# Placement of the RG-LRU input copy into the padded convolution buffer within the vector engine's stream, relative to the rotary embeddings

A Trainium2 kernel in raw Bass, reviewed for correctness before it was run.

## The reference

~~~python
import jax, jax.numpy as jnp
from jax import lax
import numpy as np
D_MODEL = 1024
BATCH = 1
SEQ = 256
DEPTH = 2
MLA_HEADS = 6
MLA_NOPE = 64
MLA_ROPE = 32
MLA_V = 64
MLA_Q_RANK = 256
MLA_KV_RANK = 128
MLA_WIDTH = MLA_HEADS * MLA_V
LRU_WIDTH = 384
LRU_BLOCKS = 6
LRU_BLOCK = LRU_WIDTH // LRU_BLOCKS
LRU_C = 8.0
CONV_WIDTH = 4
CONV_PAD = (1, 2)
SWA_Q_HEADS = 4
SWA_KV_HEADS = 2
SWA_HEAD_DIM = 64
SWA_WINDOW = 128
SWA_WIDTH = SWA_Q_HEADS * SWA_HEAD_DIM
MIX_WIDTH = MLA_WIDTH + LRU_WIDTH + SWA_WIDTH
BLOCK_Q = 128
ROPE_THETA = 10000.0
EPS = 1e-6
NEG_BIG = -1e30
IN_SPLITS = (MLA_Q_RANK, MLA_KV_RANK, MLA_ROPE,
             SWA_WIDTH, SWA_KV_HEADS * SWA_HEAD_DIM, SWA_KV_HEADS * SWA_HEAD_DIM,
             LRU_WIDTH, LRU_WIDTH)
IN_WIDTH = 1696
PEER_HEADS = 8
PEER_NKEYS = 128
PEER_EXPERTS = PEER_NKEYS * PEER_NKEYS
PEER_DKEY = 256
PEER_TOPK = 16
PEER_CHUNK = 128
kernel_name = 'hybrid_mla_rglru_swa_peer_encoder'
def rmsnorm(x, g):
    xf = x.astype(jnp.float32)
    y = xf * lax.rsqrt(jnp.mean(xf * xf, axis=-1, keepdims=True) + EPS)
    return (y * g.astype(jnp.float32)).astype(x.dtype)
def rope(x, positions):
    d = x.shape[-1]
    inv = ROPE_THETA ** (-jnp.arange(0, d, 2, dtype=jnp.float32) / d)
    ang = positions.astype(jnp.float32)[..., None] * inv
    cos = jnp.cos(ang)[:, :, None, :]
    sin = jnp.sin(ang)[:, :, None, :]
    xf = x.astype(jnp.float32)
    x1, x2 = xf[..., : d // 2], xf[..., d // 2:]
    return jnp.concatenate([x1 * cos - x2 * sin, x2 * cos + x1 * sin], axis=-1).astype(x.dtype)
def mla_mixer(c_q, c_kv, k_rope, positions, q_norm, w_uq, kv_norm, w_ukv):
    B, S, _ = c_q.shape
    q = (rmsnorm(c_q, q_norm) @ w_uq).reshape(B, S, MLA_HEADS, MLA_NOPE + MLA_ROPE)
    q_nope = q[..., :MLA_NOPE]
    q_rope = rope(q[..., MLA_NOPE:], positions)
    kv = (rmsnorm(c_kv, kv_norm) @ w_ukv).reshape(B, S, MLA_HEADS, MLA_NOPE + MLA_V)
    k_nope, v = kv[..., :MLA_NOPE], kv[..., MLA_NOPE:]
    k_r = rope(k_rope[:, :, None, :], positions)[:, :, 0]
    scale = (MLA_NOPE + MLA_ROPE) ** -0.5
    nb = S // BLOCK_Q
    def to_blocks(t):
        return jnp.moveaxis(t.reshape(B, nb, BLOCK_Q, *t.shape[2:]), 1, 0)
    def attend(qb):
        qn, qr = qb
        s = (jnp.einsum('bqhd,bkhd->bhqk', qn, k_nope, preferred_element_type=jnp.float32)
             + jnp.einsum('bqhr,bkr->bhqk', qr, k_r, preferred_element_type=jnp.float32))
        p = jax.nn.softmax(s * scale, axis=-1)
        return jnp.einsum('bhqk,bkhd->bqhd', p.astype(v.dtype), v)
    o = lax.map(attend, (to_blocks(q_nope), to_blocks(q_rope)))
    return jnp.moveaxis(o, 0, 1).reshape(B, S, MLA_WIDTH)
def _lin_combine(left, right):
    a_l, b_l = left
    a_r, b_r = right
    return a_l * a_r, a_r * b_l + b_r
def rglru_mixer(x_branch, gate_branch, conv_w, conv_b, wa, ba, wx, bx, lam):
    B, S, _ = x_branch.shape
    xc = lax.conv_general_dilated(
        x_branch, conv_w[:, None, :].astype(x_branch.dtype), window_strides=(1,),
        padding=[CONV_PAD], dimension_numbers=('NWC', 'WIO', 'NWC'),
        feature_group_count=LRU_WIDTH) + conv_b
    xf = xc.astype(jnp.float32)
    xb = xf.reshape(B, S, LRU_BLOCKS, LRU_BLOCK)
    def direction(d, reverse):
        r = jax.nn.sigmoid(jnp.einsum('bsni,nij->bsnj', xb, wa[d].astype(jnp.float32))
                           + ba[d].astype(jnp.float32)).reshape(B, S, LRU_WIDTH)
        i = jax.nn.sigmoid(jnp.einsum('bsni,nij->bsnj', xb, wx[d].astype(jnp.float32))
                           + bx[d].astype(jnp.float32)).reshape(B, S, LRU_WIDTH)
        log_a = -LRU_C * r * jax.nn.softplus(-lam[d].astype(jnp.float32))
        a = jnp.exp(log_a)
        b = jnp.sqrt(-jnp.expm1(2.0 * log_a)) * (i * xf)
        _, h = lax.associative_scan(_lin_combine, (a, b), axis=1, reverse=reverse)
        return h
    h = direction(0, False) + direction(1, True)
    return (h * jax.nn.gelu(gate_branch.astype(jnp.float32), approximate=False)).astype(x_branch.dtype)
def swa_mixer(q, k, v, positions, sink):
    B, S, _ = q.shape
    G = SWA_Q_HEADS // SWA_KV_HEADS
    nb = S // BLOCK_Q
    q = rope(q.reshape(B, S, SWA_Q_HEADS, SWA_HEAD_DIM), positions)
    q = q.reshape(B, nb, BLOCK_Q, SWA_KV_HEADS, G, SWA_HEAD_DIM)
    k = rope(k.reshape(B, S, SWA_KV_HEADS, SWA_HEAD_DIM), positions)
    v = v.reshape(B, S, SWA_KV_HEADS, SWA_HEAD_DIM)
    pad = ((0, 0), (SWA_WINDOW, SWA_WINDOW), (0, 0), (0, 0))
    def band(t):
        tp = jnp.pad(t, pad)
        views = [tp[:, j * BLOCK_Q: j * BLOCK_Q + S].reshape(B, nb, BLOCK_Q, SWA_KV_HEADS, SWA_HEAD_DIM)
                 for j in range(3)]
        return jnp.concatenate(views, axis=2)
    kb, vb = band(k), band(v)
    s = jnp.einsum('bnqkgd,bnjkd->bnkgqj', q, kb, preferred_element_type=jnp.float32) * SWA_HEAD_DIM ** -0.5
    qi = jnp.arange(BLOCK_Q)[None, :, None]
    kj = jnp.arange(3 * BLOCK_Q)[None, None, :]
    kglob = jnp.arange(nb)[:, None, None] * BLOCK_Q - SWA_WINDOW + kj
    valid = (jnp.abs(kj - SWA_WINDOW - qi) <= SWA_WINDOW) & (kglob >= 0) & (kglob < S)
    s = jnp.where(valid[None, :, None, None], s, NEG_BIG)
    sink_logit = jnp.broadcast_to(sink.astype(jnp.float32).reshape(1, 1, SWA_KV_HEADS, G, 1, 1),
                                  s.shape[:-1] + (1,))
    p = jax.nn.softmax(jnp.concatenate([s, sink_logit], axis=-1), axis=-1)[..., :-1]
    o = jnp.einsum('bnkgqj,bnjkd->bnqkgd', p.astype(vb.dtype), vb)
    return o.reshape(B, S, SWA_WIDTH)
def peer_ffn(x, wq, subkeys, u, v):
    B, S, D = x.shape
    T = B * S
    xt = x.reshape(T, D)
    q = (xt @ wq).reshape(T, PEER_HEADS, 2, PEER_DKEY // 2)
    s1 = jnp.einsum('thd,nd->thn', q[:, :, 0], subkeys[0], preferred_element_type=jnp.float32)
    s2 = jnp.einsum('thd,nd->thn', q[:, :, 1], subkeys[1], preferred_element_type=jnp.float32)
    v1, i1 = lax.top_k(s1, PEER_TOPK)
    v2, i2 = lax.top_k(s2, PEER_TOPK)
    cand = (v1[..., :, None] + v2[..., None, :]).reshape(T, PEER_HEADS, PEER_TOPK * PEER_TOPK)
    sc, ci = lax.top_k(cand, PEER_TOPK)
    e1 = jnp.take_along_axis(i1, ci // PEER_TOPK, axis=-1)
    e2 = jnp.take_along_axis(i2, ci % PEER_TOPK, axis=-1)
    nc = T // PEER_CHUNK
    expert = (e1 * PEER_NKEYS + e2).reshape(nc, PEER_CHUNK, PEER_HEADS * PEER_TOPK)
    gate = jax.nn.softmax(sc, axis=-1).astype(x.dtype).reshape(nc, PEER_CHUNK, PEER_HEADS * PEER_TOPK)
    def chunk(args):
        xc, ec, gc = args
        hid = jax.nn.gelu(jnp.einsum('cd,ced->ce', xc, u[ec]), approximate=False)
        return jnp.einsum('ce,ced->cd', gc * hid, v[ec])
    y = lax.map(chunk, (xt.reshape(nc, PEER_CHUNK, D), expert, gate))
    return y.reshape(B, S, D)
def setup_inputs(seed: int = 0) -> dict:
    key = jax.random.key(seed)
    ks = jax.random.split(key, 32)
    f32 = jnp.float32
    def nrm(k, shape, scale):
        return jax.random.normal(k, shape, f32) * scale
    def gain(k, shape):
        return 1.0 + 0.02 * jax.random.normal(k, shape, f32)
    x = nrm(ks[0], (BATCH, SEQ, D_MODEL), 1.0)
    offs = jax.random.randint(ks[1], (BATCH, 1), 0, 1024, dtype=jnp.int32)
    positions = offs + jnp.arange(SEQ, dtype=jnp.int32)[None, :]
    a_c = jax.random.uniform(ks[14], (DEPTH, 2, LRU_WIDTH), f32, minval=0.9, maxval=0.999)
    p_a = a_c ** (1.0 / LRU_C)
    lru_lambda = jnp.log(p_a) - jnp.log1p(-p_a)
    return {
        'x': x,
        'positions': positions,
        'norm_mix': gain(ks[2], (DEPTH, D_MODEL)),
        'w_in': nrm(ks[3], (DEPTH, D_MODEL, IN_WIDTH), D_MODEL ** -0.5),
        'q_norm': gain(ks[4], (DEPTH, MLA_Q_RANK)),
        'w_uq': nrm(ks[5], (DEPTH, MLA_Q_RANK, MLA_HEADS * (MLA_NOPE + MLA_ROPE)), MLA_Q_RANK ** -0.5),
        'kv_norm': gain(ks[6], (DEPTH, MLA_KV_RANK)),
        'w_ukv': nrm(ks[7], (DEPTH, MLA_KV_RANK, MLA_HEADS * (MLA_NOPE + MLA_V)), MLA_KV_RANK ** -0.5),
        'conv_w': nrm(ks[8], (DEPTH, CONV_WIDTH, LRU_WIDTH), CONV_WIDTH ** -0.5),
        'conv_b': nrm(ks[9], (DEPTH, LRU_WIDTH), 0.01),
        'lru_wa': nrm(ks[10], (DEPTH, 2, LRU_BLOCKS, LRU_BLOCK, LRU_BLOCK), LRU_BLOCK ** -0.5),
        'lru_ba': nrm(ks[11], (DEPTH, 2, LRU_BLOCKS, LRU_BLOCK), 0.01),
        'lru_wx': nrm(ks[12], (DEPTH, 2, LRU_BLOCKS, LRU_BLOCK, LRU_BLOCK), LRU_BLOCK ** -0.5),
        'lru_bx': nrm(ks[13], (DEPTH, 2, LRU_BLOCKS, LRU_BLOCK), 0.01),
        'lru_lambda': lru_lambda,
        'swa_sink': nrm(ks[15], (DEPTH, SWA_Q_HEADS), 1.0),
        'grp_norm': gain(ks[16], (DEPTH, MIX_WIDTH)),
        'w_out': nrm(ks[17], (DEPTH, MIX_WIDTH, D_MODEL), MIX_WIDTH ** -0.5),
        'norm_ffn': gain(ks[18], (DEPTH, D_MODEL)),
        'peer_wq': nrm(ks[19], (DEPTH, D_MODEL, PEER_HEADS * PEER_DKEY), D_MODEL ** -0.5),
        'peer_subkeys': nrm(ks[20], (DEPTH, 2, PEER_NKEYS, PEER_DKEY // 2), (PEER_DKEY // 2) ** -0.5),
        'peer_u': nrm(ks[21], (DEPTH, PEER_EXPERTS, D_MODEL), D_MODEL ** -0.5),
        'peer_v': nrm(ks[22], (DEPTH, PEER_EXPERTS, D_MODEL), 0.5),
        'norm_final': gain(ks[23], (D_MODEL,)),
    }
def reference(x, positions, norm_mix, w_in, q_norm, w_uq, kv_norm, w_ukv, conv_w, conv_b,
              lru_wa, lru_ba, lru_wx, lru_bx, lru_lambda, swa_sink, grp_norm, w_out,
              norm_ffn, peer_wq, peer_subkeys, peer_u, peer_v, norm_final):
    split_points = np.cumsum(IN_SPLITS)[:-1].tolist()
    g_a, g_b = MLA_WIDTH, MLA_WIDTH + LRU_WIDTH
    for l in range(DEPTH):
        xn = rmsnorm(x, norm_mix[l])
        proj = xn @ w_in[l]
        c_q, c_kv, k_r, s_q, s_k, s_v, l_x, l_g = jnp.split(proj, split_points, axis=-1)
        o_mla = mla_mixer(c_q, c_kv, k_r, positions, q_norm[l], w_uq[l], kv_norm[l], w_ukv[l])
        o_lru = rglru_mixer(l_x, l_g, conv_w[l], conv_b[l], lru_wa[l], lru_ba[l],
                            lru_wx[l], lru_bx[l], lru_lambda[l])
        o_swa = swa_mixer(s_q, s_k, s_v, positions, swa_sink[l])
        g = grp_norm[l]
        mixed = jnp.concatenate([rmsnorm(o_mla, g[:g_a]),
                                 rmsnorm(o_lru, g[g_a:g_b]),
                                 rmsnorm(o_swa, g[g_b:])], axis=-1)
        x = x + mixed @ w_out[l]
        x = x + peer_ffn(rmsnorm(x, norm_ffn[l]), peer_wq[l], peer_subkeys[l], peer_u[l], peer_v[l])
    return rmsnorm(x, norm_final)
_drawn_inputs = setup_inputs
def setup_inputs(seed=0):
    import zlib
    import numpy as np
    out = dict(_drawn_inputs(seed))
    spreads = {}
    factors = {'lru_ba': 5.697, 'lru_bx': 4.334, 'swa_sink': 7.472, 'norm_final': 2.935}
    for name, (base, spread) in spreads.items():
        noise = np.random.default_rng([zlib.crc32(name.encode()), seed]).standard_normal(out[name].shape)
        drawn = base * np.exp(spread * noise) if base else spread * noise
        out[name] = __import__('jax').numpy.asarray(drawn.astype(out[name].dtype))
    for name, factor in factors.items():
        out[name] = (out[name] * factor).astype(out[name].dtype)
    return out
~~~

## The kernel before

This version passed the check below.

Parts that the change does not touch are left out, as marked.

~~~python
from contextlib import ExitStack
import numpy as np
import concourse.bass as bass
from concourse import mybir
EPS = 1e-6
NEG_BIG = -1e30
P = 128
D = 1024
DC = D // P
SEQ = 256
NT = SEQ // P
DEPTH = 2
H_MLA, NOPE, ROPE, V_MLA = 6, 64, 32, 64
QK = NOPE + ROPE
Q_RANK, KV_RANK = 256, 128
MLA_W = H_MLA * V_MLA
LRU_W = 384
LC = LRU_W // P
LRU_C = 8.0
HALO = 3
H_SWA, KV_SWA, HD = 4, 2, 64
SWA_W = H_SWA * HD
WINDOW = 128
IN_A = Q_RANK + KV_RANK + ROPE + SWA_W + 2 * KV_SWA * HD
IN_W = IN_A + 2 * LRU_W
# ... lines 26 to 28 left out
PH = 8
NK = 128
TOP = 16
SLOTS = PH * TOP
PA, PB = 3, 4
PAIRS = PA * TOP + (TOP - PA) * PB
GT = 8
HK = NK // 2
RAWS = 4
# ... lines 38 to 41 left out
ALU = mybir.AluOpType
ACT = mybir.ActivationFunctionType
AX = mybir.AxisListType
MAX_NEG = -3.0e38
ROUND = 1.5 * 2.0 ** 23
TWO_PI_1, TWO_PI_2 = 6.28125, 0.00193500518798828125
TWO_PI_3 = 2 * np.pi - TWO_PI_1 - TWO_PI_2
PI_IN = 3.1415925
C_ID, C_IOTA, C_INV, C_MASK = 0, 128, 256, 304
C_EPS = C_MASK + NT * SEQ
C_W = C_EPS + 1
NF = HD // 2 + ROPE // 2
V_NMIX, V_NFFN, V_QN, V_KVN, V_GRP = 0, 8, 16, 18, 19
V_CW, V_CB, V_BA, V_BX, V_LAM, V_SINK = 27, 39, 42, 48, 54, 60
V_W = 64
def encoder(nc, x_in, pos_in, const_in, vec_in, w_in, w_uq, w_ukv, w_lru, w_out, w_q, sub_k,
            peer_u, peer_v, norm_f, x_spill, gates_dram, out):
    ctx = ExitStack()
    with ctx:
        def sem(name):
            return ctx.enter_context(nc.semaphore(name))
        base_byte = -(-nc.sbuf_base // 32) * 32
        ctx.enter_context(nc.sbuf_tensor("arena", [P, 53200], F32))
# ... lines 65 to 75 left out
        ARENA_A = 7744
        ARENA_B = ARENA_A + 32768
# ... lines 78 to 93 left out
        OUT_ORDER = (0, 1, 2, 6, 7, 3, 4, 5)
        wq_hi = [at(f"wq_hi{r}", ARENA_A + 16384 + D * w, [P, DC, P], F32R)
                 for r, w in enumerate(OUT_ORDER + (8, 9, 10))]
        WQ_RING = len(wq_hi)
# ... lines 98 to 108 left out
        act_g = at("act_g", ARENA_A + HK * SEQ, [P, HK * SEQ])
        lxp = at("lxp", ARENA_A, [P, LC, SEQ + HALO])
        xc = at("xc", ARENA_A + 784, [P, LC, SEQ])
        lr = at("lr", ARENA_A + 1552, [P, 2, LC, SEQ])
        li = at("li", ARENA_A + 3088, [P, 2, LC, SEQ])
        la = at("la", ARENA_A + 4624, [P, 2, LC, SEQ])
        lt = at("lt", ARENA_A + 6160, [P, 2, LC, SEQ])
        proj = at("proj", ARENA_B, [P, NT, IN_A])
        cT = at("cT", ARENA_B + 9280, [P, 3, SEQ])
# ... lines 118 to 122 left out
        prT = at("prT", ARENA_B + 10304, [P, 2, 2 * SEQ])
        lg = at("lg", ARENA_B + 11328, [P, LC, SEQ])
        sw = at("sw", ARENA_B + 12096, [P, NT * SEQ])
        raw = at("raw", ARENA_B, [P, RAWS, D])
        x_back = at("x_back", ARENA_B, [P, NT, D])
        hl = [at(f"hl{s}", ARENA_B + 4096 + 2048 * s, [P, 2, D], F32R) for s in range(2)]
        ROUTE = ARENA_B + 8192
# ... lines 130 to 148 left out
        bank = [ctx.enter_context(nc.psum_tensor(f"bank{b}", [P, 512], F32)) for b in range(8)]
# ... lines 150 to 169 left out
        x_ready, rms_ready, xs_ready, xT_ps, xT_ready = (
            sem(n) for n in ("x_ready", "rms_ready", "xs_ready", "xT_ps", "xT_ready"))
        proj_ps, proj_a, proj_d, lru_ps, lx_ready, lg_ready = (
            sem(n) for n in ("proj_ps", "proj_a", "proj_d", "lru_ps", "lx_ready", "lg_ready"))
        c_rms, cn_ready, cT_ps, cT_ready, q_ps, kv_ps, q_nope, q_rope, kv_a, k_rope, s_rope = (
            sem(n) for n in ("c_rms", "cn_ready", "cT_ps", "cT_ready", "q_ps", "kv_ps", "q_nope", "q_rope",
# ... lines 176 to 198 left out
        NG = SEQ // GT
        GB = GT // 2
        U_LOW = (HK - NG) // 4
        TURNS = HK // 4
        EARLY = 12
        def lru_bank(j):
            c = j % LC
            return bank[4 + 2 * (j // LC) + c // 2][:, (c % 2) * SEQ:(c % 2 + 1) * SEQ]
        def mix_bank(j):
            b, w = (4 + j // 2, j % 2) if j < 3 else (6, j - 3)
# ... lines 209 to 213 left out
        def _(sp):
# ... lines 215 to 218 left out
            for lay in range(DEPTH):
# ... lines 220 to 232 left out
                sp.dma_start(skT[:], sub_k[lay]).then_inc(s_sk, 16)
                sp.wait_ge(lru_ps, 6 * (lay + 1))
                sp.wait_ge(proj_ps, 4 * (lay + 1))
                sp.dma_start(wq[:, PH:], w_q[lay, :, PH:]).then_inc(s_wq1, 16)
# ... lines 237 to 242 left out
                for half in range(2):
                    for table, run in ((peer_u, 0), (peer_v, HK)):
# ... lines 245 to 255 left out
                        MID = TURNS // 2
# ... lines 257 to 296 left out
        def _(pe):
# ... lines 298 to 308 left out
            for lay in range(DEPTH):
                transpose_x(2 * lay)
                pe.wait_ge(xhi_ready, DC * (2 * lay + 1))
                HALF = IN_A // 2
# ... lines 313 to 330 left out
                pe.wait_ge(wb_lo, DC * (lay + 1))
                for j in range(2 * LC):
                    for p_, (w_, x_) in enumerate(((win_b_hi, x_hi), (win_b_lo, x_hi), (win_b_hi, xT_lo))):
                        for c in range(DC):
                            last = mm(lru_bank(j), w_[:, c, j * P:(j + 1) * P], x_[:, c, :],
                                      start=c == 0 and p_ == 0, stop=c == DC - 1 and p_ == 2)
                    last.then_inc(lru_ps, 1)
                    if j == 3:
                        pe.wait_ge(cn_ready, lay + 1)
# ... lines 340 to 347 left out
                for n in range(NT):
                    for half in range(2):
# ... lines 350 to 352 left out
                        last.then_inc(q_ps, 1)
                pe.wait_ge(lx_ready, 3 * (lay + 1))
                pe.wait_ge(lg_ready, 3 * (lay + 1))
                pe.wait_ge(s_wukv, 16 * (lay + 1))
# ... lines 357 to 363 left out
                for g in range(12):
# ... lines 365 to 368 left out
                    mm(bank[4 + (g // 2) % 4][:, (g % 2) * SEQ:(g % 2 + 1) * SEQ], wlru[:, g, :],
                       xc[:, g % LC, :], start=True, stop=True).then_inc(gates_ps, 1)
                pe.wait_ge(q_nope, 4 * (lay + 1))
                pe.wait_ge(q_rope, 4 * (lay + 1))
# ... lines 373 to 393 left out
                NH = H_MLA + H_SWA
# ... lines 395 to 471 left out
                for k in range(5):
# ... lines 473 to 478 left out
                    if k == 2:
                        pe.wait_ge(mix_a, 3 * (lay + 1))
                        pe.wait_ge(ones_ready, lay + 1)
                        pe.wait_ge(osq_ready, lay + 1)
                        for c in range(LC):
                            last = mm(osum, ones[:], lt[:, 0, c, :], start=c == 0, stop=c == LC - 1)
                        last.then_inc(osum_ps, 1)
                    if k == 1:
# ... lines 487 to 577 left out
                for half in range(2):
                    Q, G, H = q0(lay, half), halves(lay, half) * HK, lay * NG
# ... lines 580 to 598 left out
                    V, R = Q + HK, halves(lay, half) * HK // 2
# ... lines 600 to 607 left out
        def _(act):
# ... lines 609 to 629 left out
            for lay in range(DEPTH):
# ... lines 631 to 660 left out
                HALF = IN_A // 2
# ... lines 662 to 679 left out
                def split_wo(k):
                    if k == 0:
                        act.wait_ge(s_wout, 16 * (lay + 1))
                    if k == 1:
                        act.wait_ge(lru_ps, 6 * (lay + 1))
                    if k == 3:
                        act.wait_ge(gates_ps, 12 * (lay + 1))
# ... lines 687 to 689 left out
                split_wo(0)
                for c in range(LC):
                    j = LC + c
                    act.wait_ge(lru_ps, 6 * (lay + 1))
                    af(lg[:, c, :], lru_bank(j), ACT.Gelu).then_inc(lg_ready, 1)
                split_wo(1)
                split_wo(2)
# ... lines 697 to 725 left out
                NH = H_MLA + H_SWA
# ... lines 727 to 792 left out
                        act.wait_ge(gate_ps, g * 2 + (b + 1))
                        if b == 0 and (type(stored) is not int or stored):
                            act.wait_ge(gates_out[s % 2], stored)
                        src = bank[6 + b][:].rearrange("p (t i) -> p t i", t=GB)
                        af(gates[:, bass.ds(t0 * HK + b * GB * HK, GB * HK)].rearrange("p (t i) -> p t i", t=GB),
                           src[:, :, 0:HK], ACT.Copy)
                        af(gate_out[:, s % 2, b * GB * HK:(b + 1) * GB * HK].rearrange("p (t i) -> p t i", t=GB),
                           src[:, :, HK:], ACT.Copy).then_inc(gate_ready, 1)
                def store_gates(s, g, n):
                    act.wait_ge(gate_ready, g * 2 + 2)
                    nc.scalar.dma_start(gates_dram[bass.ds(n, 1)].rearrange("a p e -> p (a e)"),
                                        gate_out[:, s % 2]).then_inc(gates_out[s % 2], 16)
                def split_p(s, pair, i, v_after):
                    act.wait_ge(pf_done, v_after)
                    act.wait_ge(blk_done, pair)
                    af(p_hl[:, s, 0], act_g[:, bass.ds(i * SEQ, 2 * SEQ)], ACT.Copy).then_inc(p_hi, 1)
                Q = q0(lay, 0)
                for i in range(2 * PH):
                    if i == 4:
                        hi_at(0, Q)
                    if i == 6:
                        hi_at(1, Q)
                    if i + 4 < 2 * PH:
                        wq_split(i + 4)
                    act.wait_ge(ph_q, 16 * lay + i + 1)
                    if i >= 2:
                        act.wait_ge(ph_s, 16 * lay + i - 1)
                    af(qT[:, i % 2, :], bank[i % 2][:, 0:SEQ], ACT.Copy).then_inc(ph_qT, 1)
                for half in range(2):
                    Q, H = q0(lay, half), lay * NG
                    for s in range(4):
                        if half or s > 1:
                            hi_at(s, Q)
                        if s > 1:
                            activate(s, Q + s - 2, s - 2)
                    for first, end in ((1, U_LOW - 2), (U_LOW - 2, TURNS if half else U_LOW)):
                        with act.Fori(first, end) as m:
                            for s in range(4):
                                hi_at(s, Q, m)
                                activate(s, m * 4 + (Q + s - 2), m * 4 + (s - 2))
                        if half == 0 and first == 1:
                            act.wait_ge(ge_in, lay + 1)
                            af(sc[:], sc[:], ACT.Exp).then_inc(ge_out, 1)
                    if half == 0:
                        act.wait_ge(egT_ps, lay + 1)
                        af(egT[:, 0:2, :].rearrange("p w t -> p (w t)"), bank[6][:], ACT.Copy)
                        af(egT[:, 2, :], bank[7][:, 0:SEQ], ACT.Copy).then_inc(egT_ready, 1)
                        for s in range(4):
                            hi_at(s, Q + 4 * U_LOW)
                            if s > 2:
                                store_gates(s - 3, H + s - 3, s - 3)
                            activate(s, Q + 4 * U_LOW + s - 2, 4 * U_LOW + s - 2)
                            if s > 1:
                                copy_gates(s, H + s - 2, (s - 2) * GT, 8 * H)
                        store_gates(1, H + 1, 1)
                        copy_gates(0, H + 2, 2 * GT, 8 * (H + 2))
                        with act.Fori(1, NG // 4) as m:
                            for s in range(4):
                                hi_at(s, Q + 4 * U_LOW, m)
                                store_gates(s, m * 4 + (H + s - 2), m * 4 + (s - 2))
                                activate(s, m * 4 + (Q + 4 * U_LOW + s - 2), m * 4 + (4 * U_LOW + s - 2))
                                copy_gates(s - 1, m * 4 + (H + s - 1), m * (4 * GT) + (s - 1) * GT,
                                           m * 32 + (8 * H + 16 * ((s - 1) // 2)))
                    V, R, F = Q + HK, halves(lay, half) * HK // 2, halves(lay, half) * TURNS
                    if half:
                        split_p(0, V - 1, 0, F + 1)
                    hi_at(0, V)
                    activate(0, Q + HK - 2, HK - 2)
                    if half == 0:
                        store_gates(0, H + NG - 2, NG - 2)
                        copy_gates(1, H + NG - 1, (NG - 1) * GT, 8 * (H + NG - 2))
                        store_gates(1, H + NG - 1, NG - 1)
                        split_p(0, V - 1, 0, F + 1)
                    activate(1, Q + HK - 1, HK - 1)
                    for s in range(1, 4):
                        hi_at(s, V)
                        if s % 2:
                            split_p((s + 1) // 2 % 2, V + s - 1, s + 1, F + 1 + (s + 1) // 4)
                    with act.Fori(1, TURNS - 1) as m:
                        for s in range(4):
                            hi_at(s, V, m)
                            if s % 2:
                                split_p((s + 1) // 2 % 2, m * 4 + (V + s - 1), m * 4 + (s + 1),
                                        m + (F + 1 + (s + 1) // 4))
                    for s in range(4):
                        hi_at(s, V + HK - 4)
                        if s == 1:
                            split_p(1, V + HK - 4, HK - 2, F + TURNS)
            rms(2 * DEPTH)
        @block.vector
        def _(dve):
            v = nc.vector
            cp, tt, ts, stt = v.tensor_copy, v.tensor_tensor, v.tensor_scalar, v.scalar_tensor_tensor
            def scale_x(o_):
                for n in range(NT):
                    dve.wait_ge(rms_ready, 2 * o_ + n + 1)
                    v.reciprocal(stat[:, 2 + n:3 + n], stat[:, 2 + n:3 + n])
                    dve.drain()
                    ts(xs[:, n, :], x[:, n, :], stat[:, 2 + n:3 + n], None, ALU.mult).then_inc(xs_ready, 1)
            def copy_xT(o_, gain):
                for dst, ready in ((x_hi, xhi_ready), (xT, xT_ready)):
                    for b in (1, 3):
                        dve.wait_ge(xT_ps, 4 * o_ + b + 1)
                        for c in (2 * b, 2 * b + 1):
                            ts(dst[:, c, :], bank[4 + b][:, (c % 2) * SEQ:(c % 2 + 1) * SEQ],
                               vec[:, gain + c:gain + c + 1], None, ALU.mult).then_inc(ready, 1)
            def rotate(out1, out2, src, trig_n, heads, half):
                c0 = 0 if half == HD // 2 else HD // 2
                shape = [P, heads, 2, half]
                a = ropeA[:, 0:heads * 2 * half].rearrange("p (h w d) -> p h w d", h=heads, w=2)
                b = ropeB[:, 0:heads * 2 * half].rearrange("p (h w d) -> p h w d", h=heads, w=2)
                cs, sn = (t[:, trig_n, c0:c0 + half].unsqueeze(1).unsqueeze(1).broadcast_to(shape)
                          for t in (cos, sin))
                tt(a, src, cs, ALU.mult)
                tt(b, src, sn, ALU.mult)
                dve.drain()
                tt(out1, a[:, :, 0], b[:, :, 1], ALU.subtract)
                r = tt(out2, a[:, :, 1], b[:, :, 0], ALU.add)
                dve.drain()
                return r
            def add_experts(lay):
                dve.wait_ge(s_back, 16 * (lay + 1))
                for n in range(NT):
                    if n == 0:
                        dve.wait_ge(y_done, lay + 1)
                    else:
                        dve.wait_ge(blk_done, q0(lay + 1, 0))
                    for half in range(2):
                        w = slice(half * 512, (half + 1) * 512)
                        last = tt(x[:, n, w], x_back[:, n, w], bank[2 * n + half][:], ALU.add)
                    last.then_inc(x_ready, 1)
            def angles():
                dve.wait_ge(s_pos, 16)
                dve.wait_ge(s_const, 16)
                cp(posf[:], posi[:])
                dve.drain()
                for n in range(NT):
                    ts(ang[:, 0, n], const[:, C_INV:C_INV + NF], posf[:, n:n + 1], None, ALU.mult)
                dve.drain()
                for w, quarter in ((1, 0.0), (2, 0.25)):
                    ts(ang[:, 3], ang[:, 0], 1.0 / (2 * np.pi), quarter, ALU.mult, ALU.add)
                    dve.drain()
                    ts(ang[:, 3], ang[:, 3], ROUND, ROUND, ALU.add, ALU.subtract)
                    dve.drain()
                    src = ang[:, 0]
                    for part in (TWO_PI_1, TWO_PI_2, TWO_PI_3):
                        stt(ang[:, w], ang[:, 3], -part, src, ALU.mult, ALU.add)
                        src = ang[:, w]
                        dve.drain()
                    ts(ang[:, w], ang[:, w], quarter * 2 * np.pi, PI_IN, ALU.add, ALU.min)
                    dve.drain()
                    ts(ang[:, w], ang[:, w], -PI_IN, None, ALU.max)
                dve.drain()
                cp(ang[:, 4], ang[:, 3]).then_inc(ang_ready, 1)
            for lay in range(DEPTH):
                def split_wa(c):
                    dve.wait_ge(wa_hi, DC * lay + c + 1)
                    tt(win_a_lo[:, c], win_a[:, c], win_a_hi[c % 4][:], ALU.subtract).then_inc(wa_lo, 1)
                if lay:
                    split_wa(0)
                    split_wa(1)
                    add_experts(lay - 1)
                scale_x(2 * lay)
                dve.wait_ge(s_vec, 16 * (lay + 1))
                copy_xT(2 * lay, V_NMIX)
                for k in range(DC // 2):
                    if k == 0:
                        dve.wait_ge(xT_ready, DC * (2 * lay + 1))
                        dve.drain()
                    w = slice(2 * k, 2 * k + 2)
                    tt(xT_lo[:, w], xT[:, w], x_hi[:, w], ALU.subtract).then_inc(xT_lo_ready, 1)
                for c in range(2 if lay else 0, DC):
                    split_wa(c)
                for c in range(DC):
                    dve.wait_ge(wb_hi, DC * lay + c + 1)
                    tt(win_b_lo[:, c], win_b[:, c], win_b_hi[:, c], ALU.subtract).then_inc(wb_lo, 1)
                if lay == 0:
                    angles()
                HALF = IN_A // 2
                for half in range(2):
                    dve.wait_ge(proj_ps, 4 * lay + 2 + half + 1)
                    cp(proj[:, 1, half * HALF:(half + 1) * HALF], bank[2 + half][:, 0:HALF]).then_inc(proj_d, 1)
                dve.wait_ge(c_rms, lay + 1)
                v.reciprocal(stat[:, 8:12], stat[:, 8:12])
                dve.drain()
                for w, (c0, c1) in enumerate(((0, Q_RANK), (Q_RANK, KR0))):
                    for n in range(NT):
                        last = ts(proj[:, n, c0:c1], proj[:, n, c0:c1], stat[:, 8 + 2 * w + n:9 + 2 * w + n],
                                  None, ALU.mult)
                last.then_inc(cn_ready, 1)
                dve.wait_ge(lru_ps, 6 * (lay + 1))
                v.memset(lxp[:, :, 0:1], 0.0)
                v.memset(lxp[:, :, SEQ + 1:], 0.0)
                for c in range(LC):
                    cp(lxp[:, c, 1:SEQ + 1], lru_bank(c)).then_inc(lx_ready, 1)
                dve.wait_ge(proj_a, 2 * (lay + 1))
                dve.wait_ge(trig, 2)
                for n in range(NT):
                    src = proj[:, n, SQ0:SV0].rearrange("p (h w d) -> p h w d", h=6, w=2)
                    rotate(src[:, :, 0], src[:, :, 1], src, n, 6, HD // 2).then_inc(s_rope, 1)
                for n in range(NT):
                    src = proj[:, n, KR0:KR0 + ROPE].rearrange("p (h w d) -> p h w d", h=1, w=2)
                    rotate(src[:, :, 0], src[:, :, 1], src, n, 1, ROPE // 2)
                    cp(kb[:, n, :, NOPE:], proj[:, n, KR0:KR0 + ROPE].unsqueeze(1)
                       .broadcast_to([P, H_MLA, ROPE])).then_inc(k_rope, 1)
                for k in range(HALO + 1):
                    for c in range(LC):
                        w_ = vec[:, V_CW + LC * k + c:V_CW + LC * k + c + 1]
                        src = lxp[:, c, k:k + SEQ]
                        if k == 0:
                            last = ts(xc[:, c], src, w_, vec[:, V_CB + c:V_CB + c + 1], ALU.mult, ALU.add)
                        else:
                            last = stt(xc[:, c], src, w_, xc[:, c], ALU.mult, ALU.add)
                    if k < HALO:
                        dve.drain()
                last.then_inc(xc_ready, 1)
                for n in range(NT):
                    for half in range(2):
                        dve.wait_ge(q_nope, 4 * lay + 2 * n + half + 1)
                        src = (bank[2 * n + half][:, 0:3 * QK].rearrange("p (h d) -> p h d", h=3)[:, :, NOPE:]
                               .rearrange("p h (w d) -> p h w d", w=2))
                        dst = qb[:, n, 3 * half:3 * half + 3, NOPE:]
                        rotate(dst[:, :, 0:ROPE // 2], dst[:, :, ROPE // 2:], src, n, 3,
                               ROPE // 2).then_inc(q_rope, 1)
                dve.wait_ge(lam_u, lay + 1)
                u, z, z2, q, s8, n8 = (stat[:, 16 + 6 * k:22 + 6 * k] for k in (0, 3, 4, 5, 1, 2))
                ts(z, u, 2.0, None, ALU.add)
                dve.drain()
                v.reciprocal(z, z)
                dve.drain()
                tt(z, z, u, ALU.mult)
                dve.drain()
                tt(z2, z, z, ALU.mult)
                dve.drain()
                ts(q, z2, 1.0 / 19, None, ALU.mult)
                for k in range(8, 0, -1):
                    dve.drain()
                    stt(q, q, 1.0 / (2 * k + 1), z2, ALU.add, ALU.mult)
                ts(s8, vec[:, V_LAM:V_LAM + 6], -LRU_C, 0.0, ALU.mult, ALU.max)
                dve.drain()
                stt(q, q, 1.0, z, ALU.add, ALU.mult)
                dve.drain()
                stt(s8, q, 2 * LRU_C, s8, ALU.mult, ALU.add)
                dve.drain()
                ts(n8, s8, -1.0, None, ALU.mult)
                ts(s8, s8, 0.5, None, ALU.mult).then_inc(lam_ready, 1)
                def copy_sT(k):
                    dve.wait_ge(sT_ps, 3 * lay + k + 1)
                    cp(sT[0:HD, 2 * k:2 * k + 2].rearrange("p a t -> p (a t)"),
                       bank[4 + k % 2][0:HD, :]).then_inc(sT_ready, 1)
                NH = H_MLA + H_SWA
                def row_max(h):
                    dve.wait_ge(sc_ps, NH * lay + h + 1)
                    nm = stat[:, 84 + 2 * h:86 + 2 * h]
                    mx = stat[:, 64 + 2 * h:66 + 2 * h]
                    if h < H_MLA:
                        v.reduce_max(mx, bank[h % 2][:].rearrange("p (n k) -> p n k", n=NT), AX.X)
                        dve.drain()
                        ts(nm, mx, -QK ** -0.5, None, ALU.mult).then_inc(negm, 1)
                    else:
                        if h > H_MLA:
                            dve.wait_ge(p_ready, NH * lay + h)
                        stt(sw[:], bank[h % 2][:], HD ** -0.5, const[:, C_MASK:C_MASK + NT * SEQ], ALU.mult, ALU.add)
                        dve.drain()
                        v.reduce_max(mx, sw[:].rearrange("p (n k) -> p n k", n=NT), AX.X)
                        dve.drain()
                        g = V_SINK + h - H_MLA
                        ts(nm, mx, vec[:, g:g + 1], -1.0, ALU.max, ALU.mult)
                        dve.drain()
                        ts(stat[:, 124 + 2 * h:126 + 2 * h], nm, vec[:, g:g + 1], None, ALU.add).then_inc(negm, 1)
                def copy_pT(h):
                    dve.wait_ge(pt_ps, NH * lay + h + 1)
                    if h >= 2:
                        dve.wait_ge(o_ps, NH * lay + h - 1)
                    cp(prT[:, h % 2, :], bank[2 + h % 2][:]).then_inc(pt_ready, 1)
                def norm_o(h):
                    dve.wait_ge(o_ps, NH * lay + h + 1)
                    s_ = stat[:, 104 + 2 * h:106 + 2 * h]
                    if h >= H_MLA:
                        tt(s_, s_, stat[:, 124 + 2 * h:126 + 2 * h], ALU.add)
                        dve.drain()
                    v.reciprocal(s_, s_)
                    dve.drain()
                    for n in range(NT):
                        last = ts(o[:, n, h * HD:(h + 1) * HD], bank[6 + h % 2][:, n * HD:(n + 1) * HD],
                                  stat[:, 104 + 2 * h + n:105 + 2 * h + n], None, ALU.mult)
                    last.then_inc(o_done, 1)
                def flat(t):
                    return t[:].rearrange("p d c t -> p (d c t)")
                def lru_scan(d):
                    dve.wait_ge(b_ready, lay + 1)
                    for c in range(LC):
                        if d == 0:
                            v.tensor_tensor_scan(lr[:, 0, c, :], la[:, 0, c, :], li[:, 0, c, :], 0.0,
                                                 ALU.mult, ALU.add)
                        else:
                            v.tensor_tensor_scan(lr[:, 1, c, ::-1], la[:, 1, c, ::-1], li[:, 1, c, ::-1], 0.0,
                                                 ALU.mult, ALU.add)
                def lru_out():
                    f = [lr[:, d].rearrange("p c t -> p (c t)") for d in range(2)]
                    tt(f[0], f[0], f[1], ALU.add)
                    dve.drain()
                    tt(f[0], f[0], lg[:].rearrange("p c t -> p (c t)"), ALU.mult)
                    dve.drain()
                    tt(lt[:, 0].rearrange("p c t -> p (c t)"), f[0], f[0], ALU.mult).then_inc(osq_ready, 1)
                row_max(0)
                for h in range(NH):
                    if h + 1 < NH:
                        row_max(h + 1)
                    if h == 0:
                        copy_sT(0)
                        copy_sT(1)
                    copy_pT(h)
                    if h:
                        norm_o(h - 1)
                    if h == 1:
                        copy_sT(2)
                def scale_o(w, c0, c1):
                    dve.wait_ge(o_rms, 2 * lay + w + 1)
                    r_ = stat[:, 168 + 2 * w:170 + 2 * w]
                    v.reciprocal(r_, r_)
                    dve.drain()
                    for n in range(NT):
                        last = ts(o[:, n, c0:c1], o[:, n, c0:c1], r_[:, n:n + 1], None, ALU.mult)
                    last.then_inc(on_ready, 1)
                scale_o(0, 0, MLA_W)
                norm_o(NH - 1)
                lru_scan(0)
                scale_o(1, MLA_W, MLA_W + SWA_W)
                lru_scan(1)
                dve.drain()
                lru_out()
                dve.wait_ge(oT_ps, 2 * (lay + 1))
                for j in (3, 4):
                    for dst in (mix_hi, mixT):
                        last = ts(dst[:, 3 + j, :], mix_bank(j), vec[:, V_GRP + 3 + j:V_GRP + 4 + j], None, ALU.mult)
                    last.then_inc(mix_d, 1)
                dve.wait_ge(orms, lay + 1)
                v.reciprocal(lt[:, 1, 0, :], lt[:, 1, 0, :])
                dve.drain()
                for c in range(LC):
                    for dst in (mix_hi, mixT):
                        last = stt(dst[:, 3 + c, :], lr[:, 0, c, :], vec[:, V_GRP + 3 + c:V_GRP + 4 + c],
                                   lt[:, 1, 0, :], ALU.mult, ALU.mult)
                    last.then_inc(mix_d, 1)
                for n in range(NT):
                    for half in range(2):
                        dve.wait_ge(out_ps, 4 * lay + 2 * n + half + 1)
                        w = x[:, n, half * 512:(half + 1) * 512]
                        last = tt(w, w, bank[2 * n + half][:], ALU.add)
                    last.then_inc(x_ready, 1)
                scale_x(2 * lay + 1)
                copy_xT(2 * lay + 1, V_NFFN)
                def split_lo(s, q):
                    dve.wait_ge(hi_done, q + 1)
                    tt(hl[s % 2][:, 1], raw[:, s], hl[s % 2][:, 0], ALU.subtract).then_inc(lo_done, 1)
                def top16(val, idx, src, work):
                    for n in range(NT):
                        v.max(val[:, n, 0:8], src[:, n])
                    dve.drain()
                    for n in range(NT):
                        v.max_index(idx[:, n, 0:8], val[:, n, 0:8], src[:, n])
                        v.match_replace(work[:, n], val[:, n, 0:8], src[:, n], MAX_NEG)
                    dve.drain()
                    for n in range(NT):
                        v.max(val[:, n, 8:16], work[:, n])
                    dve.drain()
                    for n in range(NT):
                        last = v.max_index(idx[:, n, 8:16], val[:, n, 8:16], work[:, n])
                    return last
                def top_keys(i):
                    h, half = (i // 2 + PH // 2) % PH, i % 2
                    dve.wait_ge(ph_s, 16 * lay + i + 1)
                    tiles = [t.rearrange("p (n k) -> p n k", n=NT) for t in (score_bank[i % 4], tmp[:])]
                    top16(top_v[:, :, h, half], top_i[:, :, h, half], *tiles).then_inc(top1, 1)
                def top_pairs(i):
                    h = (i + PH // 2) % PH
                    dve.wait_ge(cand_ready, PH * lay + i + 1)
                    c_ = cand[:, i % 2]
                    top16(sc[:, :, h], ci[:, :, h], c_, c_).then_inc(top2, 1)
                dve.wait_ge(xhi_ready, DC * (2 * lay + 2))
                dve.wait_ge(xT_ready, 8 * (2 * lay + 2))
                dve.wait_ge(s_spill, 16 * (lay + 1))
                for k in range(DC // 2):
                    w = slice(2 * k, 2 * k + 2)
                    tt(x_lo[:, w], xT[:, w], x_hi[:, w], ALU.subtract).then_inc(xlo_ready, 1)
                for i in range(PH):
                    top_keys(2 * i)
                    top_keys(2 * i + 1)
                    if i:
                        top_pairs(i - 1)
                top_pairs(PH - 1)
                dve.drain()
                s3 = sc[:].rearrange("p n h s -> p (n h) s")
                big = stat[:, 208:224]
                cp(big, s3[:, :, 0])
                dve.drain()
                tt(s3, s3, big.unsqueeze(2).broadcast_to([P, NT * PH, TOP]), ALU.subtract).then_inc(ge_in, 1)
                cif = ci[:].rearrange("p n h s -> p (n h s)")
                caf = ca[:].rearrange("p w n h s -> p w (n h s)")
                SKIP = PA * (TOP - PB)
# ... lines 1194 to 1196 left out
                ts(caf[:, 1], cif, 2, None, ALU.logical_shift_right)
                cp(tmp[:], cif)
                dve.drain()
                cp(cff, caf)
                dve.drain()
                stt(cff[:, 0], cff[:, 1], -float(SKIP // PB), cff[:, 0], ALU.add, ALU.max)
# ... lines 1203 to 1208 left out
                tt(cff[:, 1], b16, tmp[:], ALU.add)
                cp(top_f[:].rearrange("p n h w s -> p (n h w s)"), top_i[:].rearrange("p n h w s -> p (n h w s)"))
                dve.drain()
                shape = [P, NT, TOP, TOP]
# ... lines 1213 to 1246 left out
                for half in range(2):
                    Q, H = q0(lay, half), lay * NG
# ... lines 1249 to 1276 left out
                    V, R, F = Q + HK, halves(lay, half) * HK // 2, halves(lay, half) * TURNS
# ... lines 1278 to 1314 left out
        def _(pool):
            for lay in range(DEPTH):
# ... lines 1317 to 1328 left out
                nc.gpsimd.tensor_tensor(two, two, xc[:].rearrange("p c t -> p (c t)").unsqueeze(1)
                                        .broadcast_to([P, 2, LC * SEQ]), ALU.mult)
                def split_mix(k):
                    if k < 3:
# ... lines 1333 to 1396 left out
def kernel(**inputs):
# ... lines 1398 to 1400 left out
    L = DEPTH
# ... lines 1402 to 1420 left out
    win = np.concatenate([win[..., :IN_A].reshape(L, P, -1), win[..., IN_A:].reshape(L, P, -1)], axis=2)
    gates = np.stack([a["lru_wa"], a["lru_wx"]], axis=2).reshape(L, 2, 2, LC, 2, 64, 64)
    gates = gates.transpose(0, 4, 5, 1, 2, 3, 6).reshape(L, P, 12, 64)
    wq = a["peer_wq"].reshape(L, DC, P, 2 * PH, P).transpose(0, 2, 3, 1, 4)
# ... lines 1425 to 1434 left out
    args = [nc.dram_tensor(k, v_.shape, mybir.dt.from_np(v_.dtype), kind="ExternalInput").ap()
            for k, v_ in arrays.items()]
    spill = nc.dram_tensor("x_spill_dram", (P, NT, D), F32, kind="Internal").ap()
    out = nc.dram_tensor("out_dram", (P, NT, D), F32, kind="ExternalOutput").ap()
    gates_dram = nc.dram_tensor("gates_dram", (SEQ // GT, P, GT * HK), F32, kind="Internal").ap()
# ... lines 1440 to 1444 left out
~~~

## The change

The vector engine used to wait for all six LRU projection matmuls and copy three of them from PSUM into the padded buffer `lxp` before rotating the sliding-window queries and keys and the MLA shared key. The change moves that wait, the two halo memsets and the three copies to just after the rotations. The rotations depend only on `proj` and the trig tables, so they can overlap the LRU matmuls on the tensor engine. The copies then stand directly in front of the depthwise convolution that reads them.

~~~diff
--- before.py
+++ after.py
@@ -979,13 +979,8 @@
                     for n in range(NT):
                         last = ts(proj[:, n, c0:c1], proj[:, n, c0:c1], stat[:, 8 + 2 * w + n:9 + 2 * w + n],
                                   None, ALU.mult)
                 last.then_inc(cn_ready, 1)
-                dve.wait_ge(lru_ps, 6 * (lay + 1))
-                v.memset(lxp[:, :, 0:1], 0.0)
-                v.memset(lxp[:, :, SEQ + 1:], 0.0)
-                for c in range(LC):
-                    cp(lxp[:, c, 1:SEQ + 1], lru_bank(c)).then_inc(lx_ready, 1)
                 dve.wait_ge(proj_a, 2 * (lay + 1))
                 dve.wait_ge(trig, 2)
                 for n in range(NT):
                     src = proj[:, n, SQ0:SV0].rearrange("p (h w d) -> p h w d", h=6, w=2)
@@ -994,8 +989,13 @@
                     src = proj[:, n, KR0:KR0 + ROPE].rearrange("p (h w d) -> p h w d", h=1, w=2)
                     rotate(src[:, :, 0], src[:, :, 1], src, n, 1, ROPE // 2)
                     cp(kb[:, n, :, NOPE:], proj[:, n, KR0:KR0 + ROPE].unsqueeze(1)
                        .broadcast_to([P, H_MLA, ROPE])).then_inc(k_rope, 1)
+                dve.wait_ge(lru_ps, 6 * (lay + 1))
+                v.memset(lxp[:, :, 0:1], 0.0)
+                v.memset(lxp[:, :, SEQ + 1:], 0.0)
+                for c in range(LC):
+                    cp(lxp[:, c, 1:SEQ + 1], lru_bank(c)).then_inc(lx_ready, 1)
                 for k in range(HALO + 1):
                     for c in range(LC):
                         w_ = vec[:, V_CW + LC * k + c:V_CW + LC * k + c + 1]
                         src = lxp[:, c, k:k + SEQ]
~~~

## The check

The check is the build for the chip, then a run in the instruction-level simulator with its race detector on. The run must end, and the outputs must be finite and agree with the reference within bounds. The ways it can end:

A. it passes
B. a data race: two accesses to the same memory (SBUF, PSUM or DRAM) that nothing orders, a PSUM bank conflict among them
C. a semaphore race: a wait that different increments can meet, or an increment or clear that is not ordered with a wait and can change what the wait sees
D. deadlock or hang: instructions wait on each other for ever, whether the build finds the cycle, the simulator stops, or the run times out
E. NaN or inf turns up in an output or on the way
F. wrong values: finite, but they differ from the reference by more than the check allows
G. a read of memory that was never written or still holds another tile's data, or an access out of bounds
H. the build refuses the kernel: no space, an operand or instruction that the hardware rules do not allow, or a check of the builder such as low-precision accumulation
I. the chip stops the program with an error

## The review, before the run

**Read of `lxp` after its write, both on the vector engine (least trusted).** The moved block is two memsets of `lxp` and three `cp(lxp[:, c, 1:SEQ + 1], lru_bank(c))`. The next instruction is now the first convolution tap, `ts(xc[:, c], src, w_, ...)` with `src = lxp[:, c, k:k + SEQ]`.

At k=0 the tap for channel chunk c reads columns 0..255. Column 0 comes from `v.memset(lxp[:, :, 0:1], 0.0)` and columns 1..255 from the copy. Between producer and consumer there is no `dve.drain()`. The copies increment `lx_ready`, but in the code shown only PE waits on it. The `lru_ps` wait stands before the writes, so it orders nothing after them.

In the old order four `rotate` calls stood between the copies and the taps, and each contains two `dve.drain()` calls. Those drains ordered the pair incidentally. After the move, the last drain before the tap is inside the last `rotate`, ahead of the writes.

Two other vector instructions do lie between each copy and its tap: `cp` 1 and 2 for c=0, `cp` 2 and `ts` 0 for c=1, `ts` 0 and 1 for c=2. The question is whether that distance is accepted as order. The Trainium skill's page "VectorE: DVE Perf Modes" says the automatic pipeline flush does not make a same-engine read-after-write safe. It measured one intervening op hiding the stale read, but that is timing rather than an ordering edge.

The kernel does not rely on distance either. The convolution has the same three-instruction spacing on `xc` from tap to tap and still uses `if k < HALO: dve.drain()`. `top16` and `angles` drain in the same way. Every visible vector read-after-write has a drain or a semaphore between its ends except this one. A race detector should report the copy or memset of `lxp` against the k=0 tap in layer 0.

Taps k=1..3 are safe, because the drain after k=0 covers column 256 and the tail memset at columns 257..258.

**Earlier start of the rotations.** The rotations and the `kb` write no longer sit behind `lru_ps >= 6*(lay+1)`. If `kb`, `ropeA` or `ropeB` shared bytes with `win_b_hi` or `win_b_lo`, this would be a second race against PE. Their addresses are not shown. `proj` itself is already written after `proj_ps` alone, without `lru_ps`.

**PSUM banks.** `lru_bank(0..2)` lies in banks 4, 4 and 5. ACT reads banks 6, 6 and 7 for `lg`. PE waits for `lx_ready` at 3*(lay+1) and `lg_ready` at 3*(lay+1) before the next phase, so a later copy only delays PE. Safe as far as shown.

**Counts.** `lx_ready` still gets 3 increments per layer, `s_rope` 2 and `k_rope` 2. `xc_ready` still gets one. Nothing is lost or doubled.

**Deadlock.** `lx_ready` now also depends on `proj_a` and `trig`. This would form a cycle only if ACT produced one of them after waiting for PE work that follows PE's `lx_ready` wait. ACT's `proj_a` needs the projection matmuls, which come earlier. ACT's `trig` line is hidden, so a small risk remains.

**Reuse of `lxp` and `xc`.** The `lru_ps` wait still precedes the writes into ARENA_A, so the old weights are finished there. Layer 1 repeats the same order.

**Shapes, dtypes, numerics.** These are unchanged. Executed in program order, the values would be identical, so wrong values are not the first expected symptom.

The repair is one `dve.drain()` between the copies and the tap loop.

A 9%, B 82%, C 1%, D 4%, E 1%, F 2%, G 1%, H 0%, I 0%

Forecast: B.

## The result

The version failed with a data race.

~~~text
RaceCondition: Single-core race (core 0)
READ(lxp_105) without proper synchronization with prior op WRITE(lxp_105) which is DVE instruction #76, but this READ is only synchronized with DVE instructions through #74.
Prior Instruction I-8207 : DVE Memset wait:S[lru_ps]>=6 out=[dt.float32@lxp_105_set:[[777, 128], [259, 3]]] mode=Const constant=0 
Current Instruction I-8212 : DVE TensorScalarPtr out=[dt.float32@xc_106_set:[[768, 128], [1, 256]]] in=[dt.float32@lxp_105_set:[[777, 128], [1, 256]], dt.float32@vec_52_set+27:[[64, 128], [1, 1]], dt.float32@vec_52_set+39:[[64, 128], [1, 1]]] op0=AluOpType.mult reverse0=False op1=AluOpType.add reverse1=False apply_transpose=False is_tensor_scalar_addr=False is_scalar_tensor_tensor=False is_tensor_tensor_scan=False negate_second_output=False 
~~~

## The repair

A later version passed the same check. Against the failing version:

~~~diff
--- before.py
+++ after.py
@@ -989,18 +989,19 @@
                     src = proj[:, n, KR0:KR0 + ROPE].rearrange("p (h w d) -> p h w d", h=1, w=2)
                     rotate(src[:, :, 0], src[:, :, 1], src, n, 1, ROPE // 2)
                     cp(kb[:, n, :, NOPE:], proj[:, n, KR0:KR0 + ROPE].unsqueeze(1)
                        .broadcast_to([P, H_MLA, ROPE])).then_inc(k_rope, 1)
                 dve.wait_ge(lru_ps, 6 * (lay + 1))
                 v.memset(lxp[:, :, 0:1], 0.0)
                 v.memset(lxp[:, :, SEQ + 1:], 0.0)
                 for c in range(LC):
                     cp(lxp[:, c, 1:SEQ + 1], lru_bank(c)).then_inc(lx_ready, 1)
+                dve.drain()
                 for k in range(HALO + 1):
                     for c in range(LC):
                         w_ = vec[:, V_CW + LC * k + c:V_CW + LC * k + c + 1]
                         src = lxp[:, c, k:k + SEQ]
                         if k == 0:
                             last = ts(xc[:, c], src, w_, vec[:, V_CB + c:V_CB + c + 1], ALU.mult, ALU.add)
                         else:
                             last = stt(xc[:, c], src, w_, xc[:, c], ALU.mult, ALU.add)
                     if k < HALO:
~~~

## Why

**The fault.** The change moved the two `lxp` memsets and the three copies `cp(lxp[:, c, 1:SEQ + 1], lru_bank(c)).then_inc(lx_ready, 1)` to directly in front of the convolution loop. The loop's first tap reads `src = lxp[:, c, k:k + SEQ]` on the same engine. No drain and no semaphore wait stands between those writes and that read.

**The message, counted out.** The vector stream up to this point in layer 0 is fully printed. Leaving drains and waits out, its instructions are:

- `scale_x`: 4, total 4
- `copy_xT`: 8, total 12
- the `xT_lo` subtractions: 4, total 16
- `split_wa`: 8, total 24
- the `win_b_lo` subtractions: 8, total 32
- `angles`: 1 + 2 + 2 × 7 + 1 = 18, total 50
- the `proj` copies: 2, total 52
- the reciprocal and four scalings: 5, total 57
- two sliding-window rotations: 8, total 65
- two key rotations, each four instructions followed by one `kb` copy: 10, total 75

So #74 is the last `tt` of the last `rotate`, #75 is the second `kb` copy, and #76 is `v.memset(lxp[:, :, 0:1], 0.0)`. This matches the tool. The prior operation is a Memset with `wait:S[lru_ps]>=6`, which is layer 0. Its output `[[777, 128], [259, 3]]` is column 0 of the three chunks.

The words "only synchronized with DVE instructions through #74" point to the `dve.drain()` that closes the last `rotate`. That is the last drain before the read.

Next come the tail memset (#77), the three copies (#78 to #80) and the first tap (#81). The gap from I-8207 to I-8212 is the same five places. The reader is tap k=0, c=0: it takes 256 columns from offset 0, with `vec_52_set+27` (`V_CW`) and `vec_52_set+39` (`V_CB`). It reads column 0, which #76 wrote. The four instructions in between do not count as order.

In the old order the four `rotate` calls came after the copies. Each holds two drains, so eight drains separated the writes from the taps. The move took the writes out from behind that cover.

**Other pairs.** The tool names only the first pair. By the same reading, the copies #78 to #80 against the k=0 taps are equally unordered. Taps k=1 to 3 follow the loop's own `if k < HALO: dve.drain()`, so the tail columns and column 256 were already ordered.

**The repair.** The single added line `dve.drain()` before `for k in range(HALO + 1):` removes the fault. It follows both memsets and all three copies, and it precedes every tap in both layers. It is a cure and not a silencer, because a drain waits for the engine to go idle, so the writes are complete before the first tap starts. The repair changes nothing else, and the rotations stay in their earlier place.

That version passes. The earlier start of the rotations therefore causes no other fault that the check sees. The same pass shows that making `lx_ready` wait behind `proj_a` and `trig` does not deadlock.

**Not settled.** The failing run stopped at the race, so whether its values would have been right is not shown.

## On a chip

Nothing shown settles whether this distance would go wrong on a chip. The Trainium skill's "VectorE: DVE Perf Modes" reports measured stale same-engine reads when nothing separates two Vector ops, and says one intervening op removed them. Here at least two ops lie between each writer and its tap, so the read may well come out right, but by timing rather than by any ordering.

## The review in hindsight

The forecast was right. The deciding step was to look for what had ordered the pair before the move: "In the old order four `rotate` calls stood between the copies and the taps, and each contains two `dve.drain()` calls." It then placed the last remaining drain "inside the last `rotate`, ahead of the writes", which is what the tool's "through #74" says.

It also raised the main objection, that other instructions lie in between. It closed this from the code: the tap loop has the same spacing on `xc` and still drains. The run confirms that distance is not accepted as order.

Two suspicions stayed open in the review: an overlap with the earlier rotations, and a cycle through `trig`. The passing repair keeps that placement, so neither shows up in the check. The 4% for deadlock was a fair price for lines that are left out.

## What to carry to other kernels

When a block of writes moves within one engine's stream, list the drains and waits it used to have between itself and its readers, including those hidden inside helper functions, and check whether a drain, or a wait that cannot pass before those writes have completed, still stands there. A wait in front of the writes does not order them against their readers, and intervening instructions on the same engine are not counted as order by the race detector. If the move puts producer directly before consumer, add between them a drain, or a wait on a semaphore that the producer's completion increments.
